# A change to a kernel

A Trainium2 kernel in Tile for eight cores. Each change is traced through the code before it is run; then its result is given, and at the end why.

## The inputs

From the reference program:

~~~python
D_MODEL = 1024
BATCH = 1
SEQ = 512
DEPTH = 1
A_HEADS = 8
A_DK = 128
A_DV = D_MODEL // A_HEADS
A_QK = A_HEADS * A_DK
A_V = A_HEADS * A_DV
B_HEADS = 4
B_DK = (D_MODEL // 2) // B_HEADS
B_DV = D_MODEL // B_HEADS
B_QK = B_HEADS * B_DK
B_V = B_HEADS * B_DV
GLA_RANK = 16
GLA_TAU = 16.0
CHUNK = 64
N_EXPERTS = 32
TOP_K = 4
D_FF = D_MODEL
SWIGLU_LIMIT = 7.0
SWIGLU_ALPHA = 1.702
MOE_BLOCK = 128
PLE_DIM = 256
LN_EPS = 1e-5
RMS_EPS = 1e-6
DN_ALPHA = (2.0 * DEPTH) ** 0.25
DN_BETA = (8.0 * DEPTH) ** -0.25
IN_SIZES = (A_QK, A_QK, A_V, A_V, B_QK, B_QK, B_V, B_V, GLA_RANK, D_MODEL, D_MODEL)
D_IN = sum(IN_SIZES)
kernel_name = 'hybrid_hgrn2_gla_moe_block'
_first_inputs = setup_float32
_narrow_inputs = setup_float32
~~~

## The kernel

This version passes the check below. Parts that the changes do not touch are left out, as marked.

~~~python
from contextlib import ExitStack
import numpy as np
import ml_dtypes
from concourse import mybir, bass
from concourse.kernels.custom_comms.mesh import tile_mesh_alltoall_device, tile_mesh_allgather_device
F32 = mybir.dt.float32
BF = mybir.dt.bfloat16
I16 = mybir.dt.int16
HF = mybir.dt.float16
FR = mybir.dt.float32r
AF = mybir.ActivationFunctionType
OP = mybir.AluOpType
GROUPS = [list(range(8))]
ALL8 = ("core_a", "core_b", "hbm")
ALPHA = 2.0 ** 0.25
LN_EPS = 1e-5
RMS_EPS = 1e-6
LIM = 7.0
SWA = 1.702
CAP = 112
NCH = 16
CH = 32
NRING = 25
def input_shard_spec():
    return {
        "w_gate_up": (None, ALL8, None, None),
        "w_down": (None, ALL8, None, None),
        "b_gate_up": (None, ALL8, None),
        "p": (None, None, ALL8, None),
        "hgrn_lb": (None, ALL8),
        "w_gla_up": (None, None, ("core_a", "core_b")),
# ... lines 32 to 36 left out
def bf(a):
    return np.asarray(a, np.float32).astype(ml_dtypes.bfloat16)
class K:
    pass
def kernel(tc, ins, outs):
    nc = tc.nc
    V, S, P, T, SP = nc.vector, nc.scalar, nc.gpsimd, nc.tensor, nc.sync
# ... lines 44 to 65 left out
    iota_np = np.tile((np.arange(CAP) - 1000.0)[None, :], (128, 1))
# ... lines 67 to 70 left out
    c_gsel = nc.inline_tensor(bf(gsel_np), name="c_gsel")
    def behind(*insts):
        st = ExitStack()
        for i in insts:
            st.enter_context(tc.issue_after(getattr(i, "ins", i)))
        return st
    def pool(name):
        cm = tc.sbuf_pool(name=name, bufs=1)
        return cm, cm.__enter__()
    perm_cm, perm = pool("perm")
    ps_cm = tc.psum_pool(name="ps", bufs=1)
    psp = ps_cm.__enter__()
    def ps(name, tag="f"):
        return psp.tile([128, 512], F32, name=name, tag=tag, bufs=4 if tag == "f" else 2)
    def pst(name, dt=BF):
        return psp.tile([128, 1024], dt, name=name, tag="f", bufs=4)
    ring_cm, ring = pool("ring")
    mix_cm, mix = pool("mix")
    def slot(name, shape):
        return ring.tile(shape, BF, name=name, tag="rg", bufs=NRING)
    tab = perm.tile([128, 640], BF, name="tab")
    xt = perm.tile([128, 4, 1024], BF, name="xt", tag="big1")
    for t in range(4):
        SP.dma_start(out=xt[:, t, :], in_=ins["x"][0, t * 128:(t + 1) * 128, :])
    S.dma_start(out=tab[:], in_=c_tab[:, :])
    ident, ltri, ones = tab[:, 0:128], tab[:, 128:256], tab[:, 256:384]
    fsel = tab[:, 384:640]
    vrow = mix.tile([32, 128], BF, name="vrow")
    V.memset(vrow[:], 0.0)
    eps = perm.tile([128, 4], F32, name="eps")
    for i, v in enumerate([LN_EPS, 4.0 * LN_EPS, 4.0 * 128.0 * 128.0 * RMS_EPS, 256.0 * 128.0 * RMS_EPS]):
        V.memset(eps[:, i:i + 1], v)
    S.dma_start(out=vrow[0:8, :], in_=ins["emb_ln_g"][:].rearrange("(k p) -> k p", p=128))
    S.dma_start(out=vrow[8:16, :], in_=ins["emb_ln_b"][:].rearrange("(k p) -> k p", p=128))
    S.dma_start(out=vrow[16:18, :], in_=ins["hgrn_lb"][:, :])
    S.dma_start(out=vrow[18:19, :], in_=ins["norm_a_g"][:, :])
    S.dma_start(out=vrow[19:20, :], in_=ins["norm_b_g"][:, :])
    S.dma_start(out=vrow[20:21, :], in_=ins["b_gla_up"][:, :])
    W = ins["w_in"]
    def wload(dst, col, n):
        return SP.dma_start(out=dst, in_=W[0, :, bass.ds(col, n)].rearrange("(k p) c -> p k c", p=128))
    hd = (pid // 2) * 128
# ... lines 113 to 115 left out
    w_lr = mix.tile([128, 8, 16], BF, name="w_lr")
# ... lines 117 to 128 left out
    xo = mix.tile([128, 512], BF, name="xo")
    for h in range(2):
        SP.dma_start(out=xo[h * 64:(h + 1) * 64, :], in_=ins["x"][0, bass.ds(pid * 64, 64), h * 512:(h + 1) * 512])
    gsel = mix.tile([8, 128], BF, name="gsel")
    SP.dma_start(out=gsel[:], in_=c_gsel[bass.ds(pid, 1), :, :].rearrange("o k m -> (o k) m"))
    wproj = slot("wproj", [128, 8, 256])
    SP.dma_start(out=wproj[:], in_=ins["w_proj_a"][0, :, :].rearrange("(k p) c -> p k c", p=128), cond=(pid < 4), cond_hint=True)
    SP.dma_start(out=wproj[:], in_=ins["w_proj_b"][0, :, :].rearrange("(k p) c -> p k c", p=128), cond=(pid >= 4), cond_hint=True)
    w_gla = mix.tile([16, 128], BF, name="w_gla")
    P.dma_start(out=w_gla[:], in_=ins["w_gla_up"][0, :, :])
    cmask = mix.tile([128, 128], I16, name="cmask")
    P.dma_start(out=cmask[:], in_=c_mask[:, :])
    f32t = perm.tile([128, 128 + CAP], F32, name="f32t")
    P.dma_start(out=f32t[:], in_=c_f32[:, :])
    pairm, iota = f32t[:, 0:128], f32t[:, 128:128 + CAP]
    hsel = mix.tile([128, 6, 128], BF, name="hsel")
    P.memset(hsel[:], 0.0)
    P.dma_start(out=hsel[0:12, :, :], in_=c_hsel[:, :, :])
    lnrow = mix.tile([128, 512], BF, name="lnrow")
    P.memset(lnrow[:], 0.0)
    for i, n in enumerate(["emb_ln_g", "emb_ln_b"]):
        P.dma_start(out=lnrow[2 * i:2 * i + 2, :], in_=ins[n][:].rearrange("(h f) -> h f", h=2))
    for i, n in enumerate(["ln_mix_g", "ln_mix_b", "ln_moe_g", "ln_moe_b"]):
        P.dma_start(out=lnrow[4 + 2 * i:6 + 2 * i, :], in_=ins[n][0, :].rearrange("(h f) -> h f", h=2))
    b_rt = perm.tile([1, 32], BF, name="b_rt")
    P.dma_start(out=b_rt[:], in_=ins["b_router"][:, :])
    bgu_r = mix.tile([64, 128], BF, name="bgu_r")
    P.dma_start(out=bgu_r[:], in_=ins["b_gate_up"][0, :, :].rearrange("e (m p) -> (e m) p", p=128))
    bdn = perm.tile([32, 1024], BF, name="bdn")
    P.dma_start(out=bdn[:], in_=ins["b_down"][0, :, :])
    po = perm.tile([64, 256], BF, name="po")
    P.dma_start(out=po[:], in_=ins["p"][0, 0, :, :])
    def wide(name, src, n):
        ts = []
        for i in range(n):
            t = slot(name, [128, 2, 1024])
            SP.dma_start(out=t[:], in_=src[0, i * 256:(i + 1) * 256, :].rearrange("(k p) c -> p k c", p=128))
            ts.append(t)
        return ts
    wout = wide("wout", ins["w_out"], 4)
    w_rt = perm.tile([128, 8, 32], BF, name="w_rt")
    SP.dma_start(out=w_rt[:], in_=ins["w_router"][0, :, :].rearrange("(k p) c -> p k c", p=128))
    wpg = wide("wpg", ins["w_ple_gate"], 4)
    wpp = wide("wpp", ins["w_ple_proj"], 1)[0]
    pieces = {}
    order = [(e, j, kind) for e in range(4) for j in range(4) for kind in ("g", "u", "d")]
    nxt = [0]
    hist = []
    def load_pieces(n, after=None):
        for _ in range(n):
            if nxt[0] >= len(order):
                return
            e, j, kind = order[nxt[0]]
            if kind == "d":
                t = slot("wd", [128, 2, 1024])
                d = SP.dma_start(out=t[:], in_=ins["w_down"][0, e, j * 256:(j + 1) * 256, :].rearrange("(k p) c -> p k c", p=128))
            else:
                t = slot("wg", [128, 8, 256])
                c0 = j * 256 + (1024 if kind == "u" else 0)
                d = SP.dma_start(out=t[:], in_=ins["w_gate_up"][0, e, :, c0:c0 + 256].rearrange("(k p) c -> p k c", p=128))
            for prev in ([after] if after is not None else []) + (hist[-3:-2] if len(hist) >= 3 else []):
                tc.add_manual_dep(d.ins, prev.ins.name, mybir.DependencyInfo(mybir.DependencyClass.Sync, mybir.DependencyReason.DATA),
                                  reason="load pacing")
            hist.append(d)
            pieces[order[nxt[0]]] = t
            nxt[0] += 1
    load_pieces(9)
    rmask = mix.tile([128, 512], BF, name="rmask")
    P.memset(rmask[:], 1.0)
    P.memset(rmask[:].rearrange("p (c t) -> p c t", t=CH)[:, :, 0:1], 0.0)
    scs = [mix.tile([128, 512], HF, name="sc%d" % i) for i in range(2)]
    for sc in scs:
        P.memset(sc[:], 0.0)
    def table(name):
        tc.keep_in_program_order(S.preload_act_table_set(name))
    T6, T0 = "natural_log_exp_and_others", "exp_and_others"
    table(T6)
    identh = perm.tile([128, 128], HF, name="identh")
    V.tensor_copy(identh[:], tab[:, 0:128])
    xn = mix.tile([128, 4, 1024], HF, name="xn", tag="big2")
    st6 = mix.tile([128, 4, 2, 6], F32, name="st6")
    mv = mix.tile([128, 4, 2], F32, name="mv")
    rs = mix.tile([128, 4, 2], F32, name="rs")
# ... lines 212 to 224 left out
    vc = mix.tile([128, 32], F32, name="vc")
    V.tensor_copy(vc[:], vc_ps[:, 0:32])
    lbe = mix.tile([128, 5], F32, name="lbe")
# ... lines 228 to 235 left out
    hT = mix.tile([128, 8, 512], HF, name="hT")
    for kk in range(4):
# ... lines 238 to 242 left out
        for j in range(2):
# ... lines 244 to 246 left out
            else:
                S.activation(hT[:, k, :], pt[:, j * 512:(j + 1) * 512], AF.Identity, bias=vc[:, 8 + k:9 + k], scale=vc[:, k:k + 1])
    def zmat(name, w, c0, n=128, tag="f"):
        o = ps(name, tag)
        for k in range(8):
            T.matmul(o[0:n, :], lhsT=w[:, k, c0:c0 + n], rhs=hT[:, k, :], start=(k == 0), stop=(k == 7))
        return o
    def own(name, dt=F32):
        return mix.tile([128, 512], dt, name=name)
    def tmp(name, dt=F32):
        return mix.tile([128, 512], dt, name=name, tag="s32" if dt == F32 else "s16", bufs=7 if dt == F32 else 8)
# ... lines 258 to 265 left out
    def decay(nm, lg, s):
# ... lines 267 to 276 left out
        G = mix.tile([128, NCH], F32, name="G" + nm)
# ... lines 278 to 282 left out
    vt = mix.tile([128, 4, 272], HF, name="vt")
# ... lines 284 to 294 left out
    def gla_kv(nm, k, ek, vo):
# ... lines 296 to 302 left out
        St = mix.tile([128, 4, 4, 128], BF, name="St" + nm)
# ... lines 304 to 325 left out
    def gla_step(St, G, c):
        return V.scalar_tensor_tensor(St[:, c % 4, c // 4, :], St[:, (c - 1) % 4, (c - 1) // 4, :], G[:, c - 1:c],
                               St[:, c % 4, c // 4, :], OP.mult, OP.add)
    def gla_out(nm, St, qg, vo, sc):
        o = ps("o" + nm, "o")
        for t in range(4):
            T.matmul(o[:, t * 128:(t + 1) * 128], lhsT=vt[:, t, vo:vo + 128], rhs=sc[:, t * 128:(t + 1) * 128],
                     start=(t == 0), stop=False, skip_group_check=True)
        for c in range(1, NCH):
            T.matmul(o[:, c * CH:(c + 1) * CH], lhsT=St[:, (c - 1) % 4, (c - 1) // 4, :], rhs=qg[:, c * CH:(c + 1) * CH],
                     start=False, stop=(c == NCH - 1), skip_group_check=True)
        sq = tmp("sq" + nm, BF)
        S.activation(sq[:], o[:], AF.Square)
        return o, sq
# ... lines 340 to 347 left out
    nbg = mix.tile([128, 1], F32, name="nbg")
# ... lines 349 to 377 left out
    gain = mix.tile([128, 2], F32, name="gain")
    P.tensor_scalar(gain[:, 0:1], vc[:, 18:19], 0.5 * 128.0 ** 0.5, 0.0, OP.mult, OP.add)
    P.tensor_scalar(gain[:, 1:2], vc[:, 19:20], 8.0, 0.0, OP.mult, OP.add)
    def silu2(nm, c0):
        z = zmat("z_" + nm, w_rg, c0, tag="z")
        e = tmp("e" + nm)
        S.activation(e[:], z[:], AF.Tanh, scale=0.5)
        g = own("g" + nm, HF)
        with behind(last_step):
            V.scalar_tensor_tensor(g[:], e[:], 1.0, z[:], OP.add, OP.mult)
        return g
    ssb = ps("ssb")
    T.matmul(ssb[0:1, :], lhsT=tab[:, 256:257], rhs=sqB[:], start=True, stop=True)
    ssr = mix.tile([1, 512], BF, name="ssr")
    S.activation(ssr[:], ssb[0:1, :], AF.Copy)
    ss8 = mix.tile([8, 512], BF, name="ss8")
# ... lines 394 to 399 left out
    osrc = perm.tile([128, 8, 512], HF, name="osrc", tag="big1")
# ... lines 401 to 417 left out
    oall = mix.tile([128, 8, 512], HF, name="oall", tag="big2")
    tile_mesh_alltoall_device(tc, oall[:], osrc[:], "R p (S) f -> S p (R) f", replica_groups=GROUPS)
    load_pieces(4, after=dve_os)
    st = behind(act_rb, pe_rb, dve_os)
    lnb_p = perm.tile([128, 4, 512], BF, name="lnb")
    lnb_e = mix.tile([128, 2, 512], BF, name="lnb_e")
    lnb = [lnb_e[:, 0, :], lnb_e[:, 1, :]] + [lnb_p[:, i, :] for i in range(4)]
    def rows(i):
        lp = ps("lp")
        T.matmul(lp[:], lhsT=hsel[:, i, :], rhs=lnrow[:], start=True, stop=True)
        if i % 2:
            S.activation(lnb[i], lp[:], AF.Copy)
        else:
            V.tensor_copy(lnb[i], lp[:])
    rows(0)
    rows(1)
    def warm(lhsT, rhs, n):
        wp = ps("warm")
        for i in range(n):
            T.matmul(wp[:], lhsT=lhsT, rhs=rhs, start=True, stop=True)
    def ln_ht(nm, r, out, gi, pl, epb):
        s6 = pl.tile([128, 6], F32, name="s6" + nm)
        V.bn_stats(s6[:], r)
        m2 = pl.tile([128, 2], F32, name="m2" + nm)
# ... lines 442 to 448 left out
        mm = pl.tile([128, 4], F32, name="mm" + nm)
# ... lines 450 to 453 left out
        t1 = tmp("lt" + nm) if pl is mix else pl.tile([128, 512], F32, name="lt" + nm)
# ... lines 455 to 458 left out
    ho2 = mix.tile([128, 512], HF, name="ho2")
    P.tensor_scalar(ho2[:], ho[:], 2.0 * ALPHA, 0.0, OP.mult, OP.add)
    gs = mix.tile([128, 2, 512], HF, name="gs")
# ... lines 462 to 467 left out
    gy = mix.tile([128, 2, 512], HF, name="gy")
    first = None
    for m in range(2):
        yp = ps("yp")
        for k in range(8):
            mmi = T.matmul(yp[:], lhsT=wproj[:, k, m * 128:(m + 1) * 128], rhs=oall[:, k, :], start=(k == 0), stop=(k == 7))
            first = first or mmi
        dve_gy = V.scalar_tensor_tensor(gy[:, m, :], gs[:, m, :], 1.0, yp[:], OP.add, OP.mult)
    yrec = mix.tile([128, 8, 2, 64], HF, name="yrec")
    tile_mesh_alltoall_device(tc, yrec[:], gy[:], "R p m (S t) -> S p R m t", replica_groups=GROUPS)
    load_pieces(3, after=dve_gy)
    with behind(dve_gy):
        for i in range(2, 6):
            rows(i)
        pT_ps = pst("pT_ps")
        for k in range(2):
            T.transpose(pT_ps[:, k * 64:(k + 1) * 64], po[:, k * 128:(k + 1) * 128], tab[0:64, 0:64])
        pT = perm.tile([128, 2, 64], BF, name="pT")
        V.tensor_copy(pT[:].rearrange("p k t -> p (k t)"), pT_ps[:, 0:128])
        bgu_ps = pst("bgu_ps")
        T.transpose(bgu_ps[:, 0:64], bgu_r[:, :], tab[0:64, 0:64])
        bgu = perm.tile([128, 64], F32, name="bgu")
# ... lines 490 to 493 left out
    mg = mix.tile([128, 8, 64], HF, name="mg")
    V.tensor_add(mg[:].rearrange("p (j m) t -> p j m t", m=2), yrec[:, 0:4, :, :], yrec[:, 4:8, :, :])
    yo = ps("yo")
    T.matmul(yo[:], lhsT=identh[:], rhs=ho2[:], start=True, stop=False, skip_group_check=True)
    first = None
    for k in range(8):
        for h in range(2):
            mmi = T.matmul(yo[h * 64:(h + 1) * 64, :], lhsT=mg[:, k, :], rhs=wout[k // 2][:, k % 2, h * 512:(h + 1) * 512],
                           start=False, stop=(k == 7), tile_position=(0, h * 64), skip_group_check=True)
            first = first or mmi
    with behind(mmi):
        pp2_ps = ps("pp2", "z")
        for k in range(2):
            for h in range(2):
                T.matmul(pp2_ps[h * 64:(h + 1) * 64, :], lhsT=pT[:, k, :], rhs=wpp[:, k, h * 512:(h + 1) * 512],
                         start=(k == 0), stop=(k == 1), tile_position=(0, h * 64), skip_group_check=True)
        pp2 = perm.tile([128, 512], HF, name="pp2s")
        S.activation(pp2[:], pp2_ps[:], AF.Copy)
        warm(mg[:, 6:8, :].rearrange("p k t -> p (k t)"), mg[:].rearrange("p k t -> p (k t)"), 5)
    h2 = perm.tile([128, 512], HF, name="h2")
    h2g = perm.tile([128, 8, 512], HF, name="h2g", tag="big1")
    Wg = perm.tile([128, 4, 32], HF, name="Wg")
    _, dve_h2 = ln_ht("m", yo[:], h2[:], 2, mix, eps[:, 1:2])
    for nm, s_ in (("hT", hT), ("osrc", osrc), ("gy", gy), ("mg", mg)):
        if nm in dbg:
            SP.dma_start(out=dbg[nm][:], in_=s_[:])
    mix_cm.__exit__(None, None, None)
    moe_cm, mo = pool("moe")
# ... lines 522 to 526 left out
    h2T = mo.tile([128, 8, 64], HF, name="h2T")
    h2T_ps = pst("h2T_ps", HF)
    for c in range(4):
        T.transpose(h2T_ps[:, c * 128:(c + 1) * 128], h2[:, c * 128:(c + 1) * 128], identh[:])
    V.tensor_copy(h2T[:].rearrange("p (h c) t -> p h c t", h=2), h2T_ps[:, 0:512].rearrange("p (c h t) -> p h c t", c=4, h=2))
    lg_ps = ps("lg_ps")
    for k in range(8):
        T.matmul(lg_ps[0:64, 0:32], lhsT=h2T[:, k, :], rhs=w_rt[:, k, :], start=(k == 0), stop=False)
    T.matmul(lg_ps[0:64, 0:32], lhsT=tab[0:1, 256:320], rhs=b_rt[:], start=False, stop=True)
    lg = mo.tile([64, 32], F32, name="lg")
    V.tensor_copy(lg[:], lg_ps[0:64, 0:32])
    m8 = mo.tile([64, 8], F32, name="m8")
    V.max(m8[:], lg[:])
    nm = mo.tile([64, 1], F32, name="nm")
    V.tensor_scalar(nm[:], m8[:, 0:1], -1.0, 0.0, OP.mult, OP.add)
    ex = mo.tile([64, 32], F32, name="ex")
    S.activation(ex[:], lg[:], AF.Exp, bias=nm[:])
    V.memset(m8[:, 4:8], 3.0e38)
    mr = mo.tile([64, 32], F32, name="mr")
    V.match_replace(mr[:], m8[:], lg[:], -3.0e38)
    V.tensor_tensor(mr[:], lg[:], mr[:], OP.is_gt)
    sm1 = mo.tile([64, 1], F32, name="sm1")
    wtok = mo.tile([64, 32], HF, name="wtok")
    dve_wt = V.scalar_tensor_tensor(wtok[:], ex[:], 1.0, mr[:], OP.mult, OP.mult, accum_out=sm1[:])
    cc.remote_dma_broadcast_einops(Wg[:], wtok[:], remote_sem=sem_w, repeat="R (a b) e -> S (R b) a e", sizes={"a": 4, "b": 16})
    cc.wait_inc(sem_h, 16, acquire=[h2g[:]])
    cc.wait_inc(sem_w, 16, acquire=[Wg[:]])
    cc_cm.__exit__(None, None, None)
    load_pieces(48, after=dve_wt)
    pg = ps("pg", "z")
    first = None
    for k in range(8):
        for h in range(2):
            mmi = T.matmul(pg[h * 64:(h + 1) * 64, :], lhsT=h2T[:, k, :], rhs=wpg[k // 2][:, k % 2, h * 512:(h + 1) * 512],
                           start=(k == 0), stop=(k == 7), tile_position=(0, h * 64), skip_group_check=True)
            first = first or mmi
    with behind(mmi):
        warm(h2T[:, 0:2, :].rearrange("p k t -> p (k t)"), h2T[:].rearrange("p k t -> p (k t)"), 1)
    Wl = mo.tile([128, 4, 4], HF, name="Wl")
    wl_i = V.tensor_copy(Wl[:], Wg[:, :, bass.ds(pidv * 4, 4)])
    msk = mo.tile([128, 16], BF, name="msk")
    V.tensor_scalar(msk[:], Wl[:].rearrange("p a e -> p (a e)"), 0.0, 0.0, OP.is_gt, OP.add)
    pos_ps = ps("pos_ps")
    T.matmul(pos_ps[:, 0:16], lhsT=ltri, rhs=msk[:], start=True, stop=False, skip_group_check=True)
    for a in range(1, 4):
        T.matmul(pos_ps[:, 4 * a:16], lhsT=ones, rhs=msk[:, 0:16 - 4 * a], start=False, stop=(a == 3), skip_group_check=True)
    cnt_ps = ps("cnt_ps")
    for a in range(4):
        T.matmul(cnt_ps[0:1, 0:4], lhsT=tab[:, 256:257], rhs=msk[:, 4 * a:4 * a + 4], start=(a == 0), stop=(a == 3))
    pos = mo.tile([128, 16], F32, name="pos")
    V.scalar_tensor_tensor(pos[:], msk[:], -1000.0, pos_ps[:, 0:16], OP.mult, OP.add)
    Sel = mo.tile([128, 16, CAP], BF, name="Sel")
# ... lines 579 to 581 left out
    cnt = mo.tile([1, 4], mybir.dt.int32, name="cnt")
    V.tensor_scalar(cnt[:], cnt_ps[0:1, 0:4], float(CAP), 1.0, OP.min, OP.max)
    warm(h2T[:, 0:2, :].rearrange("p k t -> p (k t)"), h2T[:].rearrange("p k t -> p (k t)"), 2)
    shp = [T.shape_register(e) for e in range(4)]
    mvs = []
    def dyn(e, out, lhsT, rhs, **kw):
        mm_i = T.matmul(out.shape_from_register(shp[e]), lhsT=lhsT, rhs=rhs.shape_from_register(shp[e]), **kw)
        tc.add_manual_dep(mm_i.ins, mvs[e].ins.name, mybir.DependencyInfo(mybir.DependencyClass.NoSync, mybir.DependencyReason.DATA),
                          reason="shape register")
    def full(e, out, lhsT, rhs, **kw):
        return T.matmul(out, lhsT=lhsT, rhs=rhs, **kw)
    XT = mo.tile([128, 4, 8, CAP], BF, name="XT")
    ST = mo.tile([CAP, 4, 512], BF, name="ST")
    ws = mo.tile([CAP, 4], F32, name="ws")
    def gather(e):
        for q in range(2):
            xp = ps("xp")
            for mm in range(4):
                for a in range(4):
                    last = (dyn if a and e else full)(e, xp[:, mm * CAP:(mm + 1) * CAP], lhsT=h2g[:, q * 4 + a, mm * 128:(mm + 1) * 128],
                                         rhs=Sel[:, a * 4 + e, :], start=(mm == 0 and a == 0), stop=(a == 3), skip_group_check=True)
            dst = XT[:, e, q * 4:q * 4 + 4, :].rearrange("p m s -> p (m s)")
            if q == 0:
                V.tensor_copy(dst, xp[:, 0:4 * CAP])
            else:
                S.activation(dst, xp[:, 0:4 * CAP], AF.Copy)
        return last
    def side(e):
        sp = pst("ST_ps")
        for a in range(4):
            T.transpose(sp[0:CAP, a * 128:(a + 1) * 128], Sel[:, a * 4 + e, :], ident)
        S.activation(ST[:, e, :], sp[0:CAP, 0:512], AF.Copy)
        wp = ps("ws_ps")
        for a in range(4):
            T.matmul(wp[0:CAP, 0:1], lhsT=Sel[:, a * 4 + e, :], rhs=Wl[:, a, e:e + 1], start=(a == 0), stop=(a == 3))
        V.tensor_copy(ws[:, e:e + 1], wp[0:CAP, 0:1])
    ybuf = {}
    def ffn(e):
        act = mo.tile([128, 8, CAP], HF, name="act", tag="act", bufs=2)
        yps = [ps("y0", "o"), ps("y1", "o")]
        y = mo.tile([CAP, 1024], HF, name="ysb", tag="ysb", bufs=4)
        ybuf[e] = y
        def gu(j):
            g = mo.tile([128, 4, CAP], HF, name="gsb", tag="gsb", bufs=2)
            gg = g[:, 0:2, :].rearrange("p m s -> p (m s)")
            uu = g[:, 2:4, :].rearrange("p m s -> p (m s)")
            b0 = e * 16 + j * 2
            for q, w in ((0, pieces[(e, j, "g")]), (1, pieces[(e, j, "u")])):
                gp = ps("gu", "f" if q else "z")
                for mm in range(2):
                    for k in range(8):
                        (dyn if k else full)(e, gp[:, mm * CAP:(mm + 1) * CAP], lhsT=w[:, k, mm * 128:(mm + 1) * 128],
                                             rhs=XT[:, e, k, :], start=(mm == 0 and k == 0), stop=(k == 7), skip_group_check=True)
                for mm in range(2):
                    bias = bgu[:, b0 + q * 8 + mm:b0 + q * 8 + mm + 1]
                    if q == 0:
                        V.tensor_scalar(g[:, mm, :], gp[:, mm * CAP:(mm + 1) * CAP], bias, LIM, OP.add, OP.min)
                    else:
                        S.activation(g[:, 2 + mm, :], gp[:, mm * CAP:(mm + 1) * CAP], AF.Identity, bias=bias)
            th = mo.tile([128, 2 * CAP], HF, name="th", tag="th", bufs=2)
            S.activation(th[:], gg, AF.Tanh, scale=SWA / 2)
            V.tensor_scalar(uu, uu, LIM + 1.0, 1.0 - LIM, OP.min, OP.max)
            V.tensor_tensor(uu, uu, gg, OP.mult)
            V.scalar_tensor_tensor(act[:, 2 * j:2 * j + 2, :].rearrange("p m s -> p (m s)"), th[:], 1.0, uu, OP.add, OP.mult)
        def down(j, hs):
            wd = pieces[(e, j, "d")]
            for h in hs:
                for kk in range(2):
                    k = 2 * j + kk
                    T.matmul(yps[h][0:CAP, :], lhsT=act[:, k, :], rhs=wd[:, kk, h * 512:(h + 1) * 512],
                             start=(k == 0), stop=(k == 7))
        def yout(h):
            if h == 0:
                V.tensor_scalar(y[:, 0:512], yps[0][0:CAP, :], ws[:, e:e + 1], 0.0, OP.mult, OP.add)
            else:
                S.activation(y[:, 512:1024], yps[1][0:CAP, :], AF.Copy, scale=ws[:, e:e + 1])
        for j in range(4):
            gu(j)
            if e < 3 and j > 1:
                down(j - 2, (0, 1))
        if e < 3:
            gather(e + 1)
            side(e + 1)
            down(2, (0, 1))
            down(3, (0, 1))
            yout(0)
            yout(1)
        else:
            table(T6)
            for h in range(2):
                for j in range(4):
                    down(j, (h,))
                yout(h)
            with tc.collective(replica_groups=GROUPS, shared_outs=[prec[1][:], prec[2][:]], sems=2) as cb:
                for h in range(2):
                    combine(2 + h, (3,), (h,), cb)
                for h in range(2):
                    cb.wait_inc(cb.sems[h], 16, acquire=[prec[1 + h][:]])
    part = [mo.tile([128, 4, 1024], HF, name="partA")] + [mo.tile([128, 4, 512], HF, name="partB%d" % i) for i in range(2)]
    fin = mo.tile([128, 8, 512], BF, name="fin")
    fw = mo.tile([128, 8, 256], BF, name="fw")
    prec = [mo.tile([128, 4, 1024], HF, name="precA")] + [mo.tile([128, 4, 512], HF, name="precB%d" % i) for i in range(2)]
    def overflow():
        with tc.If(ovreg > CAP):
            wov = mo.tile([128, 16], F32, name="wov")
            V.scalar_tensor_tensor(wov[:], pos[:], CAP - 1000.0, Wl[:].rearrange("p a e -> p (a e)"), OP.is_ge, OP.mult)
            for c in range(8):
                xp = pst("oxp", HF)
                for a in range(4):
                    T.transpose(xp[:, a * 128:(a + 1) * 128], h2g[:, (c // 4) * 4 + a, (c % 4) * 128:(c % 4 + 1) * 128], identh[:])
                V.tensor_copy(fin[:, c, :], xp[:, 0:512])
            tmpb = part[2]
            for e in range(4):
                for j in range(4):
                    for q in range(2):
                        c0 = j * 256 + q * 1024
                        SP.dma_start(out=fw[:], in_=ins["w_gate_up"][0, e, :, c0:c0 + 256].rearrange("(k p) c -> p k c", p=128))
                        for mm in range(2):
                            gp = ps("ogu", "z")
                            for k in range(8):
                                T.matmul(gp[:], lhsT=fw[:, k, mm * 128:(mm + 1) * 128], rhs=fin[:, k, :], start=(k == 0), stop=(k == 7))
                            V.tensor_scalar(tmpb[:, 2 * q + mm, :], gp[:], bgu[:, e * 16 + q * 8 + j * 2 + mm:e * 16 + q * 8 + j * 2 + mm + 1],
                                            LIM + q, OP.add, OP.min)
                    for mm in range(2):
                        dst = prec[1 + j // 2][:, (2 * j + mm) % 4, :]
                        S.activation(dst, tmpb[:, mm, :], AF.Tanh, scale=SWA / 2)
                        V.tensor_scalar(tmpb[:, 2 + mm, :], tmpb[:, 2 + mm, :], 1.0 - LIM, 0.0, OP.max, OP.add)
                        V.tensor_tensor(tmpb[:, 2 + mm, :], tmpb[:, 2 + mm, :], tmpb[:, mm, :], OP.mult)
                        V.scalar_tensor_tensor(dst, dst, 1.0, tmpb[:, 2 + mm, :], OP.add, OP.mult)
                for h in range(2):
                    oy = [ps("oy") for a in range(4)]
                    for j in range(4):
                        fd = fw[:].rearrange("p k c -> p (k c)").rearrange("p (k c) -> p k c", k=2)
                        SP.dma_start(out=fd, in_=ins["w_down"][0, e, j * 256:(j + 1) * 256, :].rearrange("(k p) c -> p k c", p=128))
                        for a in range(4):
                            for kk in range(2):
                                k = 2 * j + kk
                                T.matmul(oy[a][:], lhsT=prec[1 + k // 4][:, k % 4, a * 128:(a + 1) * 128], rhs=fd[:, kk, h * 512:(h + 1) * 512],
                                         start=(k == 0), stop=(k == 7))
                    for a in range(4):
                        dst = part[0][:, a, h * 512:(h + 1) * 512]
                        V.scalar_tensor_tensor(dst, oy[a][:], wov[:, a * 4 + e:a * 4 + e + 1], dst, OP.mult, OP.add)
    def combine(bi, es, hs, cb=None):
        bi = {0: 0, 2: 1, 3: 2}[bi]
        for h in hs:
            for a in range(4):
                cp = ps("cp")
                for i, e in enumerate(es):
                    T.matmul(cp[:], lhsT=ST[:, e, a * 128:(a + 1) * 128], rhs=ybuf[e][:, h * 512:(h + 1) * 512],
                             start=(i == 0), stop=(i == len(es) - 1))
                dst = part[bi][:, a, (h * 512 if bi == 0 else 0):(h * 512 if bi == 0 else 0) + 512]
                if a % 2 == 0:
                    V.tensor_copy(dst, cp[:])
                else:
                    S.activation(dst, cp[:], AF.Copy)
        if cb is None:
            overflow()
            tile_mesh_alltoall_device(tc, prec[bi][:], part[bi][:], "R (S b) a f -> S (R b) a f", sizes={"b": 16},
                                      replica_groups=GROUPS)
        else:
            cb.remote_dma_broadcast_einops(prec[bi][:], part[bi][:], remote_sem=cb.sems[bi - 1],
                                           rearrange="R (S b) a f -> S (R b) a f", sizes={"b": 16})
# ... lines 744 to 752 left out
    with behind(dve_sel):
        sm_ps = ps("sm_ps")
        T.matmul(sm_ps[:, 0:1], lhsT=f32t[0:64, 0:128], rhs=sm1[:], start=True, stop=True)
        sm = mo.tile([128, 2], F32, name="sm")
        V.tensor_scalar(sm[:, 0:1], sm_ps[:, 0:1], 2.0, 0.0, OP.mult, OP.add)
        V.scalar_tensor_tensor(sm[:, 1:2], sm[:, 0:1], 4.0 * LN_EPS, sm[:, 0:1], OP.mult, OP.mult)
        wT_ps = pst("wT_ps", HF)
        T.transpose(wT_ps[0:32, 0:64], wtok[:], identh[0:64, 0:64])
        wT = mo.tile([32, 64], HF, name="wT")
        V.tensor_scalar(wT[:], wT_ps[0:32, 0:64], 2.0, 0.0, OP.mult, OP.add)
        pth = mo.tile([128, 512], F32, name="pth")
        S.activation(pth[:], pg[:], AF.Tanh, scale=0.5)
        base = mo.tile([128, 512], F32, name="base")
        P.tensor_scalar(pth[:], pth[:], 1.0, 0.0, OP.add, OP.add)
        P.tensor_tensor(pth[:], pth[:], pp2[:], OP.mult)
        P.tensor_scalar(base[:], h2[:], 2.0 * ALPHA, 0.0, OP.mult, OP.add)
        P.tensor_tensor(base[:], base[:], pth[:], OP.add)
        baseh = mo.tile([128, 512], HF, name="baseh")
        P.tensor_scalar(baseh[:], base[:], sm[:, 0:1], 0.0, OP.mult, OP.add)
    with behind(dve_sel):
        ov = mo.tile([1, 4], F32, name="ov")
        V.tensor_copy(ov[:], cnt_ps[0:1, 0:4])
        V.tensor_tensor(ov[:, 0:2], ov[:, 0:2], ov[:, 2:4], OP.max)
        ovi = mo.tile([1, 1], mybir.dt.int32, name="ovi")
        V.tensor_tensor(ovi[:], ov[:, 0:1], ov[:, 1:2], OP.max)
    ovreg = None
    for e in range(4):
        ffn(e)
        if e == 2:
            ovreg = nc.values_load(ovi[0:1, 0:1], min_val=0, max_val=512)
            combine(0, (0, 1, 2), (0, 1))
    mp = ps("mp")
    T.matmul(mp[:], lhsT=identh[:], rhs=baseh[:], start=True, stop=False, skip_group_check=True)
    for h in range(2):
        T.matmul(mp[h * 64:(h + 1) * 64, :], lhsT=wT[:], rhs=bdn[:, h * 512:(h + 1) * 512], start=False, stop=False,
                 tile_position=(0, h * 64), skip_group_check=True)
    for bi in range(2):
        for i in range(8):
                a, h = (i // 2, i % 2) if bi == 0 else (i % 4, i // 4)
                rhs = prec[0][:, a, h * 512:(h + 1) * 512] if bi == 0 else prec[1 + h][:, a, :]
                mmf = T.matmul(mp[h * 64:(h + 1) * 64, :], lhsT=fsel[:, a * 64:(a + 1) * 64], rhs=rhs,
                         start=False, stop=(bi == 1 and a == 3), tile_position=(0, h * 64), skip_group_check=True)
    fo = mo.tile([128, 512], BF, name="fo")
    ln_ht("f", mp[:], fo[:], 4, mo, sm[:, 1:2])
    tile_mesh_allgather_device(tc, fin[:], fo[:], "R p f -> S p R f", replica_groups=GROUPS)
    for h in range(2):
        eng = SP if h == 0 else S
# ... lines 800 to 806 left out
~~~

## The check

Each version is built for the chip and then run in the instruction-level simulator with its race detector on. The run must end, and the outputs must be finite and agree with the reference within bounds. A version can fail by a data race, a semaphore race, a deadlock, NaN or inf, wrong values, a read of memory that it has not written, or a refusal by the build. The simulator fills memory that was never written with NaN and refuses most reads of bytes that still belong to an earlier tile. Tile gives a tile its slot at its first write; tiles of one tag take their slots in the order in which the code first writes them, while other ready work may be reordered; a deadlock over slots is found when the kernel is built. The race detector takes semaphore waits and drains, with what follows from them, as order. Queue order serves between TensorE's matmuls and transposes, except in the row-tile case below; on another engine it does not order a compute instruction's write after an earlier compute instruction's read, whatever the distance. It also counts as data races, when nothing orders them, two engines on one PSUM bank and 32-partition quadrant, reads included; two matmuls from different row tiles of one tiling mode into one bank and quadrant; and two Pool instructions in which different Q7 cores both read or both write the same 16 partitions, the cores being counted from each operand's start partition. A wait on an engine's compute instruction covers its earlier compute instructions. Most reads of SBUF or PSUM bytes last written under another tensor's name are refused, padding included.

## Change 1, to the kernel above

~~~diff
--- before.py
+++ after.py
@@ -17,6 +17,7 @@
 RMS_EPS = 1e-6
 LIM = 7.0
 SWA = 1.702
+GLO = -1000.0
 CAP = 112
 NCH = 16
 CH = 32
@@ -168,8 +169,6 @@
     wout = wide("wout", ins["w_out"], 4)
     w_rt = perm.tile([128, 8, 32], BF, name="w_rt")
     SP.dma_start(out=w_rt[:], in_=ins["w_router"][0, :, :].rearrange("(k p) c -> p k c", p=128))
-    wpg = wide("wpg", ins["w_ple_gate"], 4)
-    wpp = wide("wpp", ins["w_ple_proj"], 1)[0]
     pieces = {}
     order = [(e, j, kind) for e in range(4) for j in range(4) for kind in ("g", "u", "d")]
     nxt = [0]
@@ -192,7 +191,7 @@
             hist.append(d)
             pieces[order[nxt[0]]] = t
             nxt[0] += 1
-    load_pieces(9)
+    load_pieces(15)
     rmask = mix.tile([128, 512], BF, name="rmask")
     P.memset(rmask[:], 1.0)
     P.memset(rmask[:].rearrange("p (c t) -> p c t", t=CH)[:, :, 0:1], 0.0)
@@ -475,7 +474,7 @@
         dve_gy = V.scalar_tensor_tensor(gy[:, m, :], gs[:, m, :], 1.0, yp[:], OP.add, OP.mult)
     yrec = mix.tile([128, 8, 2, 64], HF, name="yrec")
     tile_mesh_alltoall_device(tc, yrec[:], gy[:], "R p m (S t) -> S p R m t", replica_groups=GROUPS)
-    load_pieces(3, after=dve_gy)
+    load_pieces(4, after=dve_gy)
     with behind(dve_gy):
         for i in range(2, 6):
             rows(i)
@@ -502,13 +501,6 @@
                            start=False, stop=(k == 7), tile_position=(0, h * 64), skip_group_check=True)
             first = first or mmi
     with behind(mmi):
-        pp2_ps = ps("pp2", "z")
-        for k in range(2):
-            for h in range(2):
-                T.matmul(pp2_ps[h * 64:(h + 1) * 64, :], lhsT=pT[:, k, :], rhs=wpp[:, k, h * 512:(h + 1) * 512],
-                         start=(k == 0), stop=(k == 1), tile_position=(0, h * 64), skip_group_check=True)
-        pp2 = perm.tile([128, 512], HF, name="pp2s")
-        S.activation(pp2[:], pp2_ps[:], AF.Copy)
         warm(mg[:, 6:8, :].rearrange("p k t -> p (k t)"), mg[:].rearrange("p k t -> p (k t)"), 5)
     h2 = perm.tile([128, 512], HF, name="h2")
     h2g = perm.tile([128, 8, 512], HF, name="h2g", tag="big1")
@@ -532,7 +524,7 @@
     lg_ps = ps("lg_ps")
     for k in range(8):
         T.matmul(lg_ps[0:64, 0:32], lhsT=h2T[:, k, :], rhs=w_rt[:, k, :], start=(k == 0), stop=False)
-    T.matmul(lg_ps[0:64, 0:32], lhsT=tab[0:1, 256:320], rhs=b_rt[:], start=False, stop=True)
+    pe_lg = T.matmul(lg_ps[0:64, 0:32], lhsT=tab[0:1, 256:320], rhs=b_rt[:], start=False, stop=True)
     lg = mo.tile([64, 32], F32, name="lg")
     V.tensor_copy(lg[:], lg_ps[0:64, 0:32])
     m8 = mo.tile([64, 8], F32, name="m8")
@@ -553,15 +545,10 @@
     cc.wait_inc(sem_w, 16, acquire=[Wg[:]])
     cc_cm.__exit__(None, None, None)
     load_pieces(48, after=dve_wt)
-    pg = ps("pg", "z")
-    first = None
-    for k in range(8):
-        for h in range(2):
-            mmi = T.matmul(pg[h * 64:(h + 1) * 64, :], lhsT=h2T[:, k, :], rhs=wpg[k // 2][:, k % 2, h * 512:(h + 1) * 512],
-                           start=(k == 0), stop=(k == 7), tile_position=(0, h * 64), skip_group_check=True)
-            first = first or mmi
-    with behind(mmi):
-        warm(h2T[:, 0:2, :].rearrange("p k t -> p (k t)"), h2T[:].rearrange("p k t -> p (k t)"), 1)
+    wpg = wide("wpg", ins["w_ple_gate"], 4)
+    wpp = wide("wpp", ins["w_ple_proj"], 1)[0]
+    with behind(pe_lg):
+        warm(h2T[:, 0:2, :].rearrange("p k t -> p (k t)"), h2T[:].rearrange("p k t -> p (k t)"), 10)
     Wl = mo.tile([128, 4, 4], HF, name="Wl")
     wl_i = V.tensor_copy(Wl[:], Wg[:, :, bass.ds(pidv * 4, 4)])
     msk = mo.tile([128, 16], BF, name="msk")
@@ -588,6 +575,7 @@
         mm_i = T.matmul(out.shape_from_register(shp[e]), lhsT=lhsT, rhs=rhs.shape_from_register(shp[e]), **kw)
         tc.add_manual_dep(mm_i.ins, mvs[e].ins.name, mybir.DependencyInfo(mybir.DependencyClass.NoSync, mybir.DependencyReason.DATA),
                           reason="shape register")
+        return mm_i
     def full(e, out, lhsT, rhs, **kw):
         return T.matmul(out, lhsT=lhsT, rhs=rhs, **kw)
     XT = mo.tile([128, 4, 8, CAP], BF, name="XT")
@@ -598,7 +586,7 @@
             xp = ps("xp")
             for mm in range(4):
                 for a in range(4):
-                    last = (dyn if a and e else full)(e, xp[:, mm * CAP:(mm + 1) * CAP], lhsT=h2g[:, q * 4 + a, mm * 128:(mm + 1) * 128],
+                    last = (dyn if a else full)(e, xp[:, mm * CAP:(mm + 1) * CAP], lhsT=h2g[:, q * 4 + a, mm * 128:(mm + 1) * 128],
                                          rhs=Sel[:, a * 4 + e, :], start=(mm == 0 and a == 0), stop=(a == 3), skip_group_check=True)
             dst = XT[:, e, q * 4:q * 4 + 4, :].rearrange("p m s -> p (m s)")
             if q == 0:
@@ -615,68 +603,89 @@
         for a in range(4):
             T.matmul(wp[0:CAP, 0:1], lhsT=Sel[:, a * 4 + e, :], rhs=Wl[:, a, e:e + 1], start=(a == 0), stop=(a == 3))
         V.tensor_copy(ws[:, e:e + 1], wp[0:CAP, 0:1])
-    ybuf = {}
+    ybuf, acts, yps = {}, {}, {}
+    def gu(e, j):
+        if j == 0:
+            acts[e] = mo.tile([128, 8, CAP], BF, name="act", tag="act", bufs=2)
+            yps[e] = [ps("y0", "o"), ps("y1", "o")]
+            ybuf[e] = mo.tile([CAP, 1024], HF, name="ysb", tag="ysb", bufs=4)
+        g = mo.tile([128, 4, CAP], HF, name="gsb", tag="gsb", bufs=2)
+        gg = g[:, 0:2, :].rearrange("p m s -> p (m s)")
+        uu = g[:, 2:4, :].rearrange("p m s -> p (m s)")
+        b0 = e * 16 + j * 2
+        for q, w in ((0, pieces[(e, j, "g")]), (1, pieces[(e, j, "u")])):
+            gp = ps("gu", "f" if q else "z")
+            for mm in range(2):
+                for k in range(8):
+                    (dyn if k else full)(e, gp[:, mm * CAP:(mm + 1) * CAP], lhsT=w[:, k, mm * 128:(mm + 1) * 128],
+                        rhs=XT[:, e, k, :], start=(mm == 0 and k == 0), stop=(k == 7), skip_group_check=True)
+            for mm in range(2):
+                bias = bgu[:, b0 + q * 8 + mm:b0 + q * 8 + mm + 1]
+                if q == 0:
+                    V.tensor_scalar(g[:, mm, :], gp[:, mm * CAP:(mm + 1) * CAP], bias, LIM, OP.add, OP.min)
+                else:
+                    S.activation(g[:, 2 + mm, :], gp[:, mm * CAP:(mm + 1) * CAP], AF.Identity, bias=bias)
+        th = mo.tile([128, 2 * CAP], HF, name="th", tag="th", bufs=2)
+        S.activation(th[:], gg, AF.Tanh, scale=SWA / 2)
+        V.tensor_scalar(uu, uu, LIM + 1.0, 1.0 - LIM, OP.min, OP.max)
+        V.scalar_tensor_tensor(uu, gg, GLO, uu, OP.max, OP.mult)
+        V.scalar_tensor_tensor(acts[e][:, 2 * j:2 * j + 2, :].rearrange("p m s -> p (m s)"), th[:], 1.0, uu, OP.add, OP.mult)
+    def down_t(e, j):
+        wd = pieces[(e, j, "d")]
+        for kk in range(2):
+            for m in range(8):
+                (dyn if j or kk else full)(e, yps[e][m // 4][:, (m % 4) * CAP:(m % 4 + 1) * CAP], lhsT=wd[:, kk, m * 128:(m + 1) * 128],
+                    rhs=acts[e][:, 2 * j + kk, :], start=(j == 0 and kk == 0 and m % 4 == 0), stop=(j == 3 and kk == 1),
+                    skip_group_check=True)
+    def finish(e):
+        tr = pst("y_tr")
+        for m in range(8):
+            T.transpose(tr[0:CAP, m * 128:(m + 1) * 128], yts[e][:, m, :], ident)
+        V.tensor_scalar(ybuf[e][:, 0:512], tr[0:CAP, 0:512], ws[:, e:e + 1], 0.0, OP.mult, OP.add)
+        S.activation(ybuf[e][:, 512:1024], tr[0:CAP, 512:1024], AF.Copy, scale=ws[:, e:e + 1])
+    yts = {}
+    def evac_t(e):
+        yt = mo.tile([128, 8, CAP], BF, name="yt")
+        yts[e] = yt
+        V.tensor_copy(yt[:, 0:4, :].rearrange("p m s -> p (m s)"), yps[e][0][:, 0:4 * CAP])
+        S.activation(yt[:, 4:8, :].rearrange("p m s -> p (m s)"), yps[e][1][:, 0:4 * CAP], AF.Copy)
     def ffn(e):
-        act = mo.tile([128, 8, CAP], HF, name="act", tag="act", bufs=2)
-        yps = [ps("y0", "o"), ps("y1", "o")]
-        y = mo.tile([CAP, 1024], HF, name="ysb", tag="ysb", bufs=4)
-        ybuf[e] = y
-        def gu(j):
-            g = mo.tile([128, 4, CAP], HF, name="gsb", tag="gsb", bufs=2)
-            gg = g[:, 0:2, :].rearrange("p m s -> p (m s)")
-            uu = g[:, 2:4, :].rearrange("p m s -> p (m s)")
-            b0 = e * 16 + j * 2
-            for q, w in ((0, pieces[(e, j, "g")]), (1, pieces[(e, j, "u")])):
-                gp = ps("gu", "f" if q else "z")
-                for mm in range(2):
-                    for k in range(8):
-                        (dyn if k else full)(e, gp[:, mm * CAP:(mm + 1) * CAP], lhsT=w[:, k, mm * 128:(mm + 1) * 128],
-                                             rhs=XT[:, e, k, :], start=(mm == 0 and k == 0), stop=(k == 7), skip_group_check=True)
-                for mm in range(2):
-                    bias = bgu[:, b0 + q * 8 + mm:b0 + q * 8 + mm + 1]
-                    if q == 0:
-                        V.tensor_scalar(g[:, mm, :], gp[:, mm * CAP:(mm + 1) * CAP], bias, LIM, OP.add, OP.min)
-                    else:
-                        S.activation(g[:, 2 + mm, :], gp[:, mm * CAP:(mm + 1) * CAP], AF.Identity, bias=bias)
-            th = mo.tile([128, 2 * CAP], HF, name="th", tag="th", bufs=2)
-            S.activation(th[:], gg, AF.Tanh, scale=SWA / 2)
-            V.tensor_scalar(uu, uu, LIM + 1.0, 1.0 - LIM, OP.min, OP.max)
-            V.tensor_tensor(uu, uu, gg, OP.mult)
-            V.scalar_tensor_tensor(act[:, 2 * j:2 * j + 2, :].rearrange("p m s -> p (m s)"), th[:], 1.0, uu, OP.add, OP.mult)
-        def down(j, hs):
-            wd = pieces[(e, j, "d")]
-            for h in hs:
-                for kk in range(2):
-                    k = 2 * j + kk
-                    T.matmul(yps[h][0:CAP, :], lhsT=act[:, k, :], rhs=wd[:, kk, h * 512:(h + 1) * 512],
-                             start=(k == 0), stop=(k == 7))
-        def yout(h):
+        gu(e, 0)
+        if e > 0:
+            finish(e - 1)
+        gu(e, 1)
+        gu(e, 2)
+        down_t(e, 0)
+        gu(e, 3)
+        down_t(e, 1)
+        gather(e + 1)
+        side(e + 1)
+        down_t(e, 2)
+        down_t(e, 3)
+        evac_t(e)
+    def ffn_last(e):
+        gu(e, 0)
+        finish(e - 1)
+        gu(e, 1)
+        combine(0, (0, 1, 2), (0, 1))
+        gu(e, 2)
+        gu(e, 3)
+        baseh = ple()
+        table(T6)
+        for h in range(2):
+            for k in range(8):
+                T.matmul(yps[e][h][0:CAP, :], lhsT=acts[e][:, k, :], rhs=pieces[(e, k // 2, "d")][:, k % 2, h * 512:(h + 1) * 512],
+                         start=(k == 0), stop=(k == 7))
             if h == 0:
-                V.tensor_scalar(y[:, 0:512], yps[0][0:CAP, :], ws[:, e:e + 1], 0.0, OP.mult, OP.add)
+                V.tensor_scalar(ybuf[e][:, 0:512], yps[e][0][0:CAP, :], ws[:, e:e + 1], 0.0, OP.mult, OP.add)
             else:
-                S.activation(y[:, 512:1024], yps[1][0:CAP, :], AF.Copy, scale=ws[:, e:e + 1])
-        for j in range(4):
-            gu(j)
-            if e < 3 and j > 1:
-                down(j - 2, (0, 1))
-        if e < 3:
-            gather(e + 1)
-            side(e + 1)
-            down(2, (0, 1))
-            down(3, (0, 1))
-            yout(0)
-            yout(1)
-        else:
-            table(T6)
+                S.activation(ybuf[e][:, 512:1024], yps[e][1][0:CAP, :], AF.Copy, scale=ws[:, e:e + 1])
+        with tc.collective(replica_groups=GROUPS, shared_outs=[prec[1][:], prec[2][:]], sems=2) as cb:
             for h in range(2):
-                for j in range(4):
-                    down(j, (h,))
-                yout(h)
-            with tc.collective(replica_groups=GROUPS, shared_outs=[prec[1][:], prec[2][:]], sems=2) as cb:
-                for h in range(2):
-                    combine(2 + h, (3,), (h,), cb)
-                for h in range(2):
-                    cb.wait_inc(cb.sems[h], 16, acquire=[prec[1 + h][:]])
+                combine(2 + h, (3,), (h,), cb)
+            for h in range(2):
+                cb.wait_inc(cb.sems[h], 16, acquire=[prec[1 + h][:]])
+        return baseh
     part = [mo.tile([128, 4, 1024], HF, name="partA")] + [mo.tile([128, 4, 512], HF, name="partB%d" % i) for i in range(2)]
     fin = mo.tile([128, 8, 512], BF, name="fin")
     fw = mo.tile([128, 8, 256], BF, name="fw")
@@ -691,28 +700,32 @@
                     T.transpose(xp[:, a * 128:(a + 1) * 128], h2g[:, (c // 4) * 4 + a, (c % 4) * 128:(c % 4 + 1) * 128], identh[:])
                 V.tensor_copy(fin[:, c, :], xp[:, 0:512])
             tmpb = part[2]
-            for e in range(4):
+            bcur = mo.tile([128, 16], F32, name="bcur")
+            wcur = mo.tile([128, 4], F32, name="wcur")
+            with tc.For_i(0, 4, 1) as e:
+                V.tensor_copy(bcur[:], bgu[:, bass.ds(e * 16, 16)])
+                V.tensor_copy(wcur[:], wov[:].rearrange("p (a e) -> p e a", e=4)[:, bass.ds(e, 1), :].rearrange("p o a -> p (o a)"))
                 for j in range(4):
                     for q in range(2):
                         c0 = j * 256 + q * 1024
-                        SP.dma_start(out=fw[:], in_=ins["w_gate_up"][0, e, :, c0:c0 + 256].rearrange("(k p) c -> p k c", p=128))
+                        SP.dma_start(out=fw[:], in_=ins["w_gate_up"][0, bass.ds(e, 1), :, c0:c0 + 256].rearrange("o (k p) c -> p (o k) c", p=128))
                         for mm in range(2):
                             gp = ps("ogu", "z")
                             for k in range(8):
                                 T.matmul(gp[:], lhsT=fw[:, k, mm * 128:(mm + 1) * 128], rhs=fin[:, k, :], start=(k == 0), stop=(k == 7))
-                            V.tensor_scalar(tmpb[:, 2 * q + mm, :], gp[:], bgu[:, e * 16 + q * 8 + j * 2 + mm:e * 16 + q * 8 + j * 2 + mm + 1],
+                            V.tensor_scalar(tmpb[:, 2 * q + mm, :], gp[:], bcur[:, q * 8 + j * 2 + mm:q * 8 + j * 2 + mm + 1],
                                             LIM + q, OP.add, OP.min)
                     for mm in range(2):
                         dst = prec[1 + j // 2][:, (2 * j + mm) % 4, :]
                         S.activation(dst, tmpb[:, mm, :], AF.Tanh, scale=SWA / 2)
                         V.tensor_scalar(tmpb[:, 2 + mm, :], tmpb[:, 2 + mm, :], 1.0 - LIM, 0.0, OP.max, OP.add)
-                        V.tensor_tensor(tmpb[:, 2 + mm, :], tmpb[:, 2 + mm, :], tmpb[:, mm, :], OP.mult)
+                        V.scalar_tensor_tensor(tmpb[:, 2 + mm, :], tmpb[:, mm, :], GLO, tmpb[:, 2 + mm, :], OP.max, OP.mult)
                         V.scalar_tensor_tensor(dst, dst, 1.0, tmpb[:, 2 + mm, :], OP.add, OP.mult)
                 for h in range(2):
                     oy = [ps("oy") for a in range(4)]
                     for j in range(4):
                         fd = fw[:].rearrange("p k c -> p (k c)").rearrange("p (k c) -> p k c", k=2)
-                        SP.dma_start(out=fd, in_=ins["w_down"][0, e, j * 256:(j + 1) * 256, :].rearrange("(k p) c -> p k c", p=128))
+                        SP.dma_start(out=fd, in_=ins["w_down"][0, bass.ds(e, 1), j * 256:(j + 1) * 256, :].rearrange("o (k p) c -> p (o k) c", p=128))
                         for a in range(4):
                             for kk in range(2):
                                 k = 2 * j + kk
@@ -720,7 +733,7 @@
                                          start=(k == 0), stop=(k == 7))
                     for a in range(4):
                         dst = part[0][:, a, h * 512:(h + 1) * 512]
-                        V.scalar_tensor_tensor(dst, oy[a][:], wov[:, a * 4 + e:a * 4 + e + 1], dst, OP.mult, OP.add)
+                        V.scalar_tensor_tensor(dst, oy[a][:], wcur[:, a:a + 1], dst, OP.mult, OP.add)
     def combine(bi, es, hs, cb=None):
         bi = {0: 0, 2: 1, 3: 2}[bi]
         for h in hs:
@@ -760,33 +773,46 @@
         T.transpose(wT_ps[0:32, 0:64], wtok[:], identh[0:64, 0:64])
         wT = mo.tile([32, 64], HF, name="wT")
         V.tensor_scalar(wT[:], wT_ps[0:32, 0:64], 2.0, 0.0, OP.mult, OP.add)
-        pth = mo.tile([128, 512], F32, name="pth")
+        base = mo.tile([128, 512], F32, name="base")
+        P.tensor_scalar(base[:], h2[:], 2.0 * ALPHA, 0.0, OP.mult, OP.add)
+    def ple():
+        pg = ps("pg", "z")
+        for k in range(8):
+            for h in range(2):
+                T.matmul(pg[h * 64:(h + 1) * 64, :], lhsT=h2T[:, k, :], rhs=wpg[k // 2][:, k % 2, h * 512:(h + 1) * 512],
+                         start=(k == 0), stop=(k == 7), tile_position=(0, h * 64), skip_group_check=True)
+        pp2_ps = ps("pp2", "z")
+        for k in range(2):
+            for h in range(2):
+                T.matmul(pp2_ps[h * 64:(h + 1) * 64, :], lhsT=pT[:, k, :], rhs=wpp[:, k, h * 512:(h + 1) * 512],
+                         start=(k == 0), stop=(k == 1), tile_position=(0, h * 64), skip_group_check=True)
+        pth = mo.tile([128, 512], HF, name="pth")
         S.activation(pth[:], pg[:], AF.Tanh, scale=0.5)
-        base = mo.tile([128, 512], F32, name="base")
-        P.tensor_scalar(pth[:], pth[:], 1.0, 0.0, OP.add, OP.add)
+        pp2 = mo.tile([128, 512], HF, name="pp2s")
+        S.activation(pp2[:], pp2_ps[:], AF.Copy)
         P.tensor_tensor(pth[:], pth[:], pp2[:], OP.mult)
-        P.tensor_scalar(base[:], h2[:], 2.0 * ALPHA, 0.0, OP.mult, OP.add)
+        P.tensor_tensor(pth[:], pth[:], pp2[:], OP.add)
         P.tensor_tensor(base[:], base[:], pth[:], OP.add)
         baseh = mo.tile([128, 512], HF, name="baseh")
         P.tensor_scalar(baseh[:], base[:], sm[:, 0:1], 0.0, OP.mult, OP.add)
+        return baseh
     with behind(dve_sel):
         ov = mo.tile([1, 4], F32, name="ov")
         V.tensor_copy(ov[:], cnt_ps[0:1, 0:4])
         V.tensor_tensor(ov[:, 0:2], ov[:, 0:2], ov[:, 2:4], OP.max)
         ovi = mo.tile([1, 1], mybir.dt.int32, name="ovi")
         V.tensor_tensor(ovi[:], ov[:, 0:1], ov[:, 1:2], OP.max)
-    ovreg = None
-    for e in range(4):
+    for e in range(3):
         ffn(e)
-        if e == 2:
-            ovreg = nc.values_load(ovi[0:1, 0:1], min_val=0, max_val=512)
-            combine(0, (0, 1, 2), (0, 1))
+    ovreg = nc.values_load(ovi[0:1, 0:1], min_val=0, max_val=512)
+    baseh = ffn_last(3)
     mp = ps("mp")
-    T.matmul(mp[:], lhsT=identh[:], rhs=baseh[:], start=True, stop=False, skip_group_check=True)
     for h in range(2):
-        T.matmul(mp[h * 64:(h + 1) * 64, :], lhsT=wT[:], rhs=bdn[:, h * 512:(h + 1) * 512], start=False, stop=False,
+        T.matmul(mp[h * 64:(h + 1) * 64, :], lhsT=wT[:], rhs=bdn[:, h * 512:(h + 1) * 512], start=True, stop=False,
                  tile_position=(0, h * 64), skip_group_check=True)
     for bi in range(2):
+        if bi:
+            T.matmul(mp[:], lhsT=identh[:], rhs=baseh[:], start=False, stop=False, skip_group_check=True)
         for i in range(8):
                 a, h = (i // 2, i % 2) if bi == 0 else (i % 4, i // 4)
                 rhs = prec[0][:, a, h * 512:(h + 1) * 512] if bi == 0 else prec[1 + h][:, a, :]
~~~

### Trace

1. Hunks in order.
- `GLO = -1000.0` is added.
- The early `wpg` and `wpp` loads (five ring slots) are removed.
- `load_pieces(9)` becomes 15, and the later 3 becomes 4.
- `pp2` leaves the `behind(mmi)` block and the `perm` pool.
- `pe_lg` names the last router matmul.
- The `pg` matmuls are removed there; `wpg` and `wpp` load after `load_pieces(48)`; ten warm matmuls go behind `pe_lg`.
- `dyn` returns its matmul, and `gather` uses `dyn` for e = 0 too.
- `ffn` is rewritten as `gu`, `down_t`, `evac_t`, `finish` and `ffn_last`, with a new tile `yt`.
- `overflow` loops with `tc.For_i` and has new tiles `bcur` and `wcur`.
- `ple()` holds the gate matmuls, with `pth` in fp16.
- `mp` starts with the `wT` matmuls and takes `identh`/`baseh` at bi = 1.

2. Ring order. First writes are the weight tiles `w_fq`, `w_vl`, `w_kq`, `w_rg`, `w_gt` 1 to 5, `wproj` 6, `wout` 7 to 10, pieces 11 to 25 (15 of them), then 26 to 29, then 30 to 33. With `NRING = 25`, tile 25 is free at once, 26 needs one release and 33 needs eight. `wproj` is released by the `yp` matmuls, while `wout[0]` and `wout[1]` are released by the `yo` matmuls. Could a load waiting on `wout` block what `yo` needs? `yo` reads `mg` (from `yrec`), `ho2`, `identh` and `wout`; their printed producers precede these loads in the code. The wait runs from load to `yo` and no printed edge runs back.

3. Ring tail. The remaining 25 pieces are tiles 34 to 58, `wpg` is 59 to 62 and `wpp` is 63. Tile 58 needs 33 releases: ten early tiles and 23 pieces, which experts 0 and 1 supply (24 pieces). Tile 63 needs 38, so 28 pieces: experts 0 and 1 plus four of expert 2. Those four go at `gu(2, 0)`, `gu(2, 1)` and `down_t(2, 0)`, all before `ple()` runs inside `ffn_last`. No piece waits on a tile consumed after it, and `hist[-3:-2]` points only backward.

4. `gather(0)` with `dyn`. For mm = 0, a = 0 the full matmul with `start` clears the bank's bits and writes 112 columns; mm = 1 to 3 at a = 0 are full and overwrite where bits are clear. The `dyn` terms a = 1 to 3 cover `cnt` columns, between 1 and 112. Does a skipped column lose a token? Positions run below the count, so the skipped selector columns are zero. `dyn` indexes `mvs[0]`; the filling of `mvs` and the call of `gather(0)` lie in the omitted lines 744 to 752, so their order is not decided here. The returned `mm_i` keeps `last` an instruction.

5. `down_t`. At j = 0, kk = 0, `full` writes m = 0 to 7; `start` falls on m = 0 and m = 4, one per bank. In each bank m % 4 = 1 to 3 find clear bits and overwrite, giving 4 × 112 = 448 columns on 128 partitions. In a middle trip, j = 1, kk = 1 is `dyn` and adds where bits are set; the last is j = 3, kk = 1. The Trainium skill's PSUM page gives this rule: without `first_mm`, set bits add and clear bits overwrite. `evac_t` reads exactly 448 columns, all written. Columns past the count hold a partial but finite sum; `ws` is zero for those rows because `Sel` is zero there.

6. `finish`. `yt` is bf16 [128, 8, 112]; each transpose gives [112, 128] bf16 against bf16 `ident`. Eight of them fill 1024 × 2 = 2048 bytes, one bank, with even contiguous runs. V and S then read that bank; the tile dependencies on the same bank serialize them. `yt` has one slot: `evac_t(1)` follows `finish(0)` inside `ffn(1)`, and `finish(2)` precedes `combine(0, (0, 1, 2), (0, 1))`, so `ybuf[2]` is written before it is read. `ws[:, e:e + 1]` came from `side(e)`.

7. Expert arithmetic. `V.scalar_tensor_tensor(uu, gg, GLO, uu, OP.max, OP.mult)` computes max(g, -1000)·u. For g below -1000 the later factor tanh + 1 is zero to fp16, so the result is unchanged; at most 1000 × 8 = 8000 fits fp16. bf16 for `act` and `yt` matches the weight precision, a small loss.

8. PSUM slots. Tags f 4, z 2 and o 2 make eight banks. `ple` takes two z tiles, `pg` and `pp2`; both are read by S. The column tiles start h = 0 on partitions 0 to 63 and h = 1 on 64 to 127, separate quadrants. Inside `overflow`, four `oy` need all f slots: the `gu` tiles and `y_tr` have readers earlier in the code, and `yps[3]` is in tag o, not yet written. Nothing printed holds an f slot across the block.

9. `overflow` loop. Is each dynamic operand well formed? `bgu[:, bass.ds(e * 16, 16)]` gives [128, 16] into `bcur`; `wov` viewed e, a at one e gives four elements of step 4 into `wcur`. The DRAM views with `(o k)` have o of size 1, so the merged dimension is k; the destinations are [128, 8, 256] and [128, 2, 1024]. `wcur[:, a:a + 1]` equals the former `wov` column. `prec[1]` and `prec[2]` serve as scratch before the collective that names them in `shared_outs`, and `ovreg` is assigned before `ffn_last(3)`.

10. `ple` value. Formerly (tanh + 1)·pp2; now tanh·pp2 + pp2, equal. `base` is written before `ple()` is traced, and `pT`, `h2T` and `sm` are written earlier too. Pool operands are all SBUF and start at partition 0, so the cores meet the same partitions. Its two z tiles are read by S, not Pool, which keeps the PSUM rule.

11. `mp`. `wT` with `start=True` at h = 0 and 1 clears and writes all four quadrants by 512 columns; the fsel matmuls at bi = 0 add. `identh`/`baseh` with `start=False` adds onto set bits over 128 partitions, then bi = 1 finishes. The sum is the same. Could row tiles conflict? All use row position 0, one row tile, and write one bank in queue order.

12. Space. Printed `perm` sums to 19,728 bytes and the ring to 25 × 4096 = 102,400. Printed `mo`: partA 8192, partB 8192, prec 16,384, fin 8192, fw 4096, ysb 8192, XT 7168, ST 4096, Sel 3584, act 3584, gsb 1792, yt 1792, base 2048, lt 2048, four tiles of 1024 (pth, pp2s, baseh, fo), h2T 1024, th 896 and about 1 KB of small ones: 86,372. The total is about 208,500 against about 212,800. Net growth is 1792 + 80 + 1024 - 1024 in `mo` less 1024 in `perm`, so 848 bytes. Omitted tiles prevent a full total, but 848 bytes is small beside the roughly 4,000 left.

13. Removed waits. `behind(mmi)` now uses `mmi` of the `yo` loop, defined there; `pe_lg` exists before its `behind`. The ten warm matmuls write an f tile that nobody reads, and `h2T` is written before. `ple` comes before `table(T6)` in the code, so its Tanh is traced under the earlier set.

14. Weighing. No race, unwritten read, slot cycle or wrong sum follows from the printed lines. The riskiest new access is the partial-width accumulation in `down_t`; `(dyn if j or kk else full)` closes it by writing every column first. The remaining doubts are the omitted filling of `mvs` before `gather(0)` and the build of the dynamic loop inside the `If`. The forecast is a pass.

Verdict before the run: it passes the check (chance of passing: 71 in 100).

### Result

The version passed the check.

## Why change 1 passed

A near version read memory that it had not written, or went out of bounds:

~~~text
concourse.bass_interp.WorkerFailure: Worker process crashed during simulation: 1 (exit code 1), 2 (exit code 1), 3 (exit code 1), 4 (exit code 1), 5 (exit code 1), 6 (exit code 1), 7 (exit code 1), 8 (exit code 1)
Worker 1 raised RuntimeError: Attempt to read data for psum tensor xp_1057 (id: 61) accessed memory that's potentially conflicting with
- warm_1006 (line 85, id: 57)
(The other workers' errors are in this exception's `raised`, and on stderr.)
~~~

From that version to this one (the hunks that bear on the fault; 10 others are left out):

~~~diff
--- before.py
+++ after.py
@@ -591,4 +577,6 @@
                           reason="shape register")
         return mm_i
+    def full(e, out, lhsT, rhs, **kw):
+        return T.matmul(out, lhsT=lhsT, rhs=rhs, **kw)
     XT = mo.tile([128, 4, 8, CAP], BF, name="XT")
     ST = mo.tile([CAP, 4, 512], BF, name="ST")
@@ -599,6 +587,6 @@
             for mm in range(4):
                 for a in range(4):
-                    last = dyn(e, xp[:, mm * CAP:(mm + 1) * CAP], lhsT=h2g[:, q * 4 + a, mm * 128:(mm + 1) * 128],
-                               rhs=Sel[:, a * 4 + e, :], start=(mm == 0 and a == 0), stop=(a == 3), skip_group_check=True)
+                    last = (dyn if a else full)(e, xp[:, mm * CAP:(mm + 1) * CAP], lhsT=h2g[:, q * 4 + a, mm * 128:(mm + 1) * 128],
+                                         rhs=Sel[:, a * 4 + e, :], start=(mm == 0 and a == 0), stop=(a == 3), skip_group_check=True)
             dst = XT[:, e, q * 4:q * 4 + 4, :].rearrange("p m s -> p (m s)")
             if q == 0:
@@ -630,5 +618,5 @@
             for mm in range(2):
                 for k in range(8):
-                    dyn(e, gp[:, mm * CAP:(mm + 1) * CAP], lhsT=w[:, k, mm * 128:(mm + 1) * 128],
+                    (dyn if k else full)(e, gp[:, mm * CAP:(mm + 1) * CAP], lhsT=w[:, k, mm * 128:(mm + 1) * 128],
                         rhs=XT[:, e, k, :], start=(mm == 0 and k == 0), stop=(k == 7), skip_group_check=True)
             for mm in range(2):
@@ -647,5 +635,5 @@
         for kk in range(2):
             for m in range(8):
-                dyn(e, yps[e][m // 4][:, (m % 4) * CAP:(m % 4 + 1) * CAP], lhsT=wd[:, kk, m * 128:(m + 1) * 128],
+                (dyn if j or kk else full)(e, yps[e][m // 4][:, (m % 4) * CAP:(m % 4 + 1) * CAP], lhsT=wd[:, kk, m * 128:(m + 1) * 128],
                     rhs=acts[e][:, 2 * j + kk, :], start=(j == 0 and kk == 0 and m % 4 == 0), stop=(j == 3 and kk == 1),
                     skip_group_check=True)
~~~

The easiest place to break is the dynamic-width accumulation. `dyn` writes only the count's columns, from 1 to `CAP` = 112 per block, while the evacuations read whole blocks: `xp[:, 0:4 * CAP]` is 448 columns.

In the near version every gather matmul was `dyn`, so columns past the count were never written under the name `xp`. `warm` and `xp` both use tag "f" with four buffers, and those bytes still belonged to `warm_1006`. The run refused the read of `xp_1057`. The message names the tensors but not the reader; it is likely `V.tensor_copy(dst, xp[:, 0:4 * CAP])` or the `S.activation` beside it.

The deciding rule comes from the check and the message: most reads of bytes last written under another tensor's name are refused. The PSUM page adds that `first_mm` clears bits, not data.

Now `(dyn if a else full)` makes the a = 0 matmul of each of the four blocks write all 112 columns; a = 1 to 3 then add over the count. `(dyn if k else full)` in `gu` and `(dyn if j or kk else full)` in `down_t` do the same for `gp` and `yps`. The near version had bare `dyn` in both, which would likely fail alike (not run). The kernel before the change had `full` first in `gather` and `gu`; its `down` used plain matmuls.

On a chip. No chip run of this version is shown, and a pass in the simulator leaves that open.

The trace in hindsight. The forecast was right. Steps 4 and 5 decided it: a full-width first write, then partial-width adds, in `gather` and `down_t`. Step 14 named `down_t` as the riskiest place; the near run stopped earlier, at `xp`, by the same mechanism. One clause of step 2 is false: it says that the printed producers of what `yo` reads precede the loads, but `mg` is written by a `V.tensor_add` that stands after `load_pieces(4, after=dve_gy)`. Its conclusion stands, since that add reads only `yrec` and does not wait for the loads.

Recounted: ring tiles 34 to 58, 59 to 62 and 63; 33 and 38 releases; 448 columns; about 208,500 bytes with roughly 4,000 left; net growth 848.

Steps 4 and 5 rested partly on left-out lines: the making of `Sel`, and the filling of `mvs` before `gather(0)`. The pass settles the `mvs` order and that the `For_i` inside the `If` builds. It does not show that the overflow arm ran with a count above 112.

To carry over. When a matmul group takes a register-held width but its PSUM tile is evacuated at full width, check that the first matmul into every column block writes the full width under that tile's name.
